# A change to a kernel

A Trainium2 kernel in Tile for eight cores. Each change is traced through the code before it is run; then its result is given, and at the end why.

## The inputs

From the reference program:

~~~python
D_MODEL = 1024
BATCH = 1
SEQ = 1024
DEPTH = 1
SSM_EXPAND = 2
SSM_D_INNER = SSM_EXPAND * D_MODEL
SSM_HEADDIM = 64
SSM_HEADS = SSM_D_INNER // SSM_HEADDIM
SSM_GROUPS = 4
SSM_HEADS_PER_GROUP = SSM_HEADS // SSM_GROUPS
SSM_STATE = 128
SSM_CONV = 4
SSM_CHUNK = 128
SSM_CONV_DIM = SSM_D_INNER + 2 * SSM_GROUPS * SSM_STATE
SSM_DT_MIN = 0.001
SSM_DT_MAX = 0.1
ATTN_HEADS = 16
ATTN_KV_HEADS = 2
ATTN_HEADDIM = 64
ATTN_GROUP = ATTN_HEADS // ATTN_KV_HEADS
WINDOW = 128
REL_BUCKETS = 32
REL_MAX_DIST = 128
D_FF = 2816
FFN_CONV = 3
DEEPNORM_ALPHA = (2.0 * DEPTH) ** 0.25
DEEPNORM_BETA = (8.0 * DEPTH) ** -0.25
LN_EPS = 1e-5
RMS_EPS = 1e-5
Z_COLS = SSM_D_INNER
XBC_COLS = SSM_CONV_DIM
DT_COLS = SSM_HEADS
Q_COLS = ATTN_HEADS * ATTN_HEADDIM
KV_COLS = ATTN_KV_HEADS * ATTN_HEADDIM
GATE_COLS = 2 * D_MODEL
IN_COLS = Z_COLS + XBC_COLS + DT_COLS + Q_COLS + 2 * KV_COLS + GATE_COLS
kernel_name = 'hybrid_ssd_swa_sink_convffn_deepnorm'
~~~

The reference program's inputs, by name, type and shape, before any split over the cores:

~~~text
x: bfloat16 [1, 1024, 1024]
rel_bias: bfloat16 [32, 16]
w_in: bfloat16 [1, 1024, 8480]
b_gate: bfloat16 [1, 2048]
ssm_conv_w: bfloat16 [1, 4, 3072]
ssm_conv_b: bfloat16 [1, 3072]
ssm_dt_bias: bfloat16 [1, 32]
ssm_a_log: bfloat16 [1, 32]
ssm_d: bfloat16 [1, 32]
ssm_norm_w: bfloat16 [1, 2048]
attn_sinks: bfloat16 [1, 16]
w_branch_ssm: bfloat16 [1, 2048, 1024]
w_branch_attn: bfloat16 [1, 1024, 1024]
w_mix_out: bfloat16 [1, 1024, 1024]
ln1_g: bfloat16 [1, 1024]
ln1_b: bfloat16 [1, 1024]
w_up: bfloat16 [1, 1024, 5632]
ffn_conv_w: bfloat16 [1, 3, 5632]
ffn_conv_b: bfloat16 [1, 5632]
w_down: bfloat16 [1, 2816, 1024]
ln2_g: bfloat16 [1, 1024]
ln2_b: bfloat16 [1, 1024]
~~~

## The kernel

This version passes the check below. Parts that the changes do not touch are left out, as marked.

~~~python
import contextlib
import math
import numpy as np
import concourse.bass as bass
from concourse import mybir
from concourse.libnrt import get_dma_mask_from_physical, logical_to_physical_core_id
BF = mybir.dt.bfloat16
F32 = mybir.dt.float32
ACT = mybir.ActivationFunctionType
ALU = mybir.AluOpType
AX = mybir.AxisListType
ds = bass.ds
ALPHA = 2.0 ** 0.25
NEG = -1.0e30
GROUPS = [list(range(8))]
def input_shard_spec():
    c8 = (None, ("core_a", "core_b", "hbm"))
    return {k: c8 for k in ("b_gate", "ssm_norm_w", "ssm_dt_bias", "ssm_a_log", "ssm_d", "attn_sinks", "rel_bias")}
def _bucket(n):
    if n < 16:
        return n
    v = np.float32(np.log(np.float32(n / 16.0))) / np.float32(math.log(128 / 16)) * np.float32(16)
    return min(31, 16 + int(v))
def kernel(tc, ins, outs):
# ... lines 25 to 27 left out
    wv = w_in[0].rearrange("(k p) c -> p k c", p=128)
    with tc.sbuf_pool(name="const", bufs=1) as cp, \
            tc.sbuf_pool(name="big", bufs=1) as bp, \
            tc.psum_pool(name="ps", bufs=1) as pp, \
            tc.tile_pool(name="dr", bufs=1, space=bass.MemoryType.DRAM) as dp:
        KB = 4096
        ph1 = contextlib.ExitStack()
        wp = ph1.enter_context(tc.sbuf_pool(name="first", bufs=2))
        def w1(shape, dt, name):
            return wp.tile(shape, dt, name=name, bufs=1)
        def big(name, shape, off, dt=BF):
            return bp.tile(shape, dt, name=name, offset=off)
        def ps(tag, shape, dt=F32, bufs=None):
            return pp.tile(shape, dt, name=tag, tag=tag, bufs={"mm": 2, "R": 2, "tr": 1, "y": 1, "cs": 1, "sp": 1}[tag])
        def after(dma, inst):
            tc.add_manual_dep(dma.ins, inst.ins.name,
                              mybir.DependencyInfo(mybir.DependencyClass.Sync, mybir.DependencyReason.DATA))
        def mm(o, l, r, start, stop):
            return nc.tensor.matmul(o, lhsT=l, rhs=r, start=start, stop=stop, skip_group_check=True)
        xst = [big(f"xst{i}", [128, 1024], i * 2048) for i in range(8)]
        xT = big("xT", [128, 8, 1024], 4 * KB)
        o = 8 * KB
        w_vd = big("w_vd", [128, 8, 72], o)
        w_q = big("w_q", [128, 8, 128], o + 1152)
        w_kk = big("w_kk", [128, 8, 128], o + 3200)
# ... lines 53 to 63 left out
        qz = big("qz", [128, 2, 1024], o + 24608)
        kk = big("kk", [128, 1024], o + 28704)
        vz = big("vz", [128, 8, 192], o + 30752)
        E_PE, E_DVE, E_ACT, E_SP = (mybir.EngineType.PE, mybir.EngineType.DVE, mybir.EngineType.Activation, mybir.EngineType.SP)
        region = contextlib.ExitStack()
        region.enter_context(tc.manual_schedule(engines={E_PE, E_DVE, E_ACT, E_SP}))
        ident = cp.tile([128, 128], BF, name="ident")
        nc.vector.memset(ident[:], 0.0)
        nc.gpsimd.affine_select(out=ident[:], in_=ident[:], compare_op=ALU.not_equal, fill=1.0, base=0,
                                pattern=[[-1, 128]], channel_multiplier=1)
# ... lines 74 to 79 left out
        rb = cp.tile([32, 2], BF, name="rb")
        nc.scalar.dma_start(out=rb[:], in_=ins["rel_bias"][:, :])
        par = cp.tile([128, 3, 4], BF, name="par")
        for j, nme in enumerate(("ssm_dt_bias", "ssm_a_log", "ssm_d")):
            nc.scalar.dma_start(out=par[:, j, :], in_=ins[nme][:, :].to_broadcast([128, 4]))
        sink = cp.tile([128, 2], BF, name="sink")
        nc.scalar.dma_start(out=sink[:], in_=ins["attn_sinks"][:, :].to_broadcast([128, 2]))
        pid = nc.partition_id()
        grp = pid // 2
        kvh = pid // 4
        bco = grp * 128 + (pid % 2) * 512
        cw, cb_ = ins["ssm_conv_w"], ins["ssm_conv_b"]
        for j, (off, n, p0) in enumerate(((pid * 256, 256, 0), (bco + 2048, 128, 256))):
            nc.gpsimd.dma_start(out=cw5[0:4, p0:p0 + n], in_=cw[0][:, ds(off, n)])
            nc.gpsimd.dma_start(out=cw5[4:5, p0:p0 + n], in_=cb_[:, ds(off, n)])
        nc.gpsimd.dma_start(out=cw5[6:7, 0:256], in_=ins["b_gate"][:, :])
        nc.gpsimd.dma_start(out=cw5[5:6, 0:256], in_=ins["ssm_norm_w"][:, :])
        nc.sync.dma_start(out=w_xs[:], in_=wv[:, :, ds(pid * 256 + 2048, 256)])
        nc.sync.dma_start(out=w_bc[:], in_=wv[:, :, ds(bco + 4096, 128)])
        nc.sync.dma_start(out=w_vd[:, :, 0:64], in_=wv[:, :, ds(kvh * 64 + 6304, 64)])
        nc.sync.dma_start(out=w_vd[:, :, 64:68], in_=wv[:, :, ds(pid * 4 + 5120, 4)])
        for i in range(4, 8):
            nc.sync.dma_start(out=xst[i][:], in_=xr[i])
        nc.sync.dma_start(out=w_q[:], in_=wv[:, :, ds(pid * 128 + 5152, 128)])
        nc.sync.dma_start(out=w_kk[:, :, 0:64], in_=wv[:, :, ds(kvh * 64 + 6176, 64)])
        nc.sync.dma_start(out=w_z[:], in_=wv[:, :, ds(pid * 256, 256)])
        wdma = [nc.sync.dma_start(out=w_g[:], in_=wv[:, :, ds(pid * 256 + 6432, 256)])]
        def wload(dst, src, dep=None):
            d = nc.sync.dma_start(out=dst, in_=src)
            after(d, wdma[-2] if len(wdma) > 1 else wdma[-1])
            if dep is not None:
                after(d, dep)
            wdma.append(d)
        pcol = w1([32, 1], F32, "pcol")
        nc.gpsimd.iota(pcol[:], pattern=[[0, 1]], base=0, channel_multiplier=1, allow_small_or_imprecise_dtypes=True)
        pwarm = ps("cs", [128, 512])
        for _ in range(5):
            mm(pwarm[:], qz[:, 0, 0:128], qz[:, 0, 0:512], True, True)
        cwT = cp.tile([128, 3, 8], F32, name="cwT")
        idx = big("idx", [32, 384], 32 * KB + 0, F32)
        gmask = big("gmask", [128, 384], 32 * KB + 1536, F32)
        gsb = big("gsb", [128, 2, 384], 32 * KB + 3072, BF)
        bias = w1([128, 2, 256], BF, "bias")
        selc = w1([128, 32], BF, "selc")
        upper = big("upper", [128, 128], 32 * KB + 5888, F32)
        lows = big("lows", [128, 128], 32 * KB + 6400, F32)
        ones = big("ones", [128, 128], 32 * KB + 6912, F32)
        ones_b = cp.tile([128, 128], BF, name="ones_b")
        maskb = w1([128, 4, 128], BF, "maskb")
        for t, v in ((selc, 0.0), (upper, 1.0), (lows, 1.0), (maskb, 0.0), (ones, 1.0), (ones_b, 1.0)):
            nc.vector.memset(t[:], v)
        nc.vector.memset(pre[:, :, 0:3], 0.0)
        nc.vector.memset(idx[:], -1.0)
        nc.vector.memset(gmask[:], NEG)
        nc.vector.memset(gmask[:, 128:256], 0.0)
        for base in (0, -32):
            nc.gpsimd.affine_select(out=selc[:], in_=selc[:], compare_op=ALU.not_equal, fill=1.0, base=base,
                                    pattern=[[-1, 32]], channel_multiplier=1)
        nc.gpsimd.affine_select(out=upper[:], in_=upper[:], compare_op=ALU.is_ge, fill=0.0, base=0,
                                pattern=[[1, 128]], channel_multiplier=-1)
        nc.gpsimd.affine_select(out=lows[:], in_=lows[:], compare_op=ALU.is_gt, fill=0.0, base=0,
                                pattern=[[-1, 128]], channel_multiplier=1)
        nc.gpsimd.affine_select(out=maskb[:], in_=maskb[:], compare_op=ALU.is_ge, fill=NEG, base=0,
                                pattern=[[0, 4], [1, 128]], channel_multiplier=-1)
        sel = w1([128, 32, 128], BF, "sel")
        nc.gpsimd.tensor_copy(out=sel[:], in_=selc[:].unsqueeze(2).to_broadcast([128, 32, 128]))
        def bucket_index():
            u = 128
            while u < 256:
                bkt = _bucket(255 - u)
                e = u
                while e < 256 and _bucket(255 - e) == bkt:
                    e += 1
                nc.vector.memset(idx[:, u:e], float(bkt))
                u = e
        region.close()
        region = contextlib.ExitStack()
        region.enter_context(tc.manual_schedule(engines={E_PE, E_DVE, E_ACT}))
        def proj(w, c0, half, done, dep=None):
            p = ps("mm", [128, 512])
            for k in range(8):
                m = mm(p[:], w[:, k, c0:c0 + 128], xT[:, k, half * 512:(half + 1) * 512], k == 0, k == 7)
                if dep is not None:
                    after(m, kept[dep])
                if k == 7:
                    done(p)
                yield
        conv_src = ((w_xs, 0), (w_xs, 128), (w_bc, 0))
        conv_dst = (xsT[:, 0, :], xsT[:, 1, :], bcm[:])
        def pre_proj(b, half):
            def done(p):
                if b == 1:
                    nc.vector.tensor_copy(out=pre[:, b, 3 + half * 512:3 + (half + 1) * 512], in_=p[:])
                else:
                    nc.scalar.copy(out=pre[:, b, 3 + half * 512:3 + (half + 1) * 512], in_=p[:])
            return proj(conv_src[b][0], conv_src[b][1], half, done)
        def conv(b, half, tag="mm"):
            hs = slice(half * 512, (half + 1) * 512)
            pc = ps(tag, [128, 512])
            for j in range(4):
                mm(pc[:], diag[:, b * 4 + j, :], pre[:, b, half * 512 + j:half * 512 + j + 512], j == 0, j == 3)
                if j == 3:
                    th = wp.tile([128, 512], BF, name="th")
                    ch = wp.tile([128, 512], BF, name="ch")
                    nc.scalar.activation(out=th[:], in_=pc[:], func=ACT.Tanh, bias=cwT[:, b, 4:5], scale=1.0)
                    nc.scalar.activation(out=ch[:], in_=pc[:], func=ACT.Identity, bias=cwT[:, b, 4:5], scale=1.0)
                    nc.vector.scalar_tensor_tensor(out=conv_dst[b][:, hs], in0=th[:], scalar=1.0, in1=ch[:], op0=ALU.add, op1=ALU.mult)
                yield
        def proj_q(half):
            hs = slice(half * 512, (half + 1) * 512)
            def done(p):
                nc.vector.tensor_scalar(out=qz[0:64, 0, hs], in0=p[0:64, :], scalar1=0.125, scalar2=None, op0=ALU.mult)
                nc.vector.tensor_scalar(out=qz[64:128, 1, hs], in0=p[64:128, :], scalar1=0.125, scalar2=None, op0=ALU.mult)
            return proj(w_q, 0, half, done)
        def proj_k(half):
            hs = slice(half * 512, (half + 1) * 512)
            def done(p):
                nc.scalar.copy(out=kk[:, hs], in_=p[:])
            return proj(w_kk, 0, half, done)
        def proj_z(b, half):
            hs = slice(half * 512, (half + 1) * 512)
            def done(p):
                th = wp.tile([128, 512], BF, name="th")
                nc.scalar.activation(out=th[:], in_=p[:], func=ACT.Tanh, scale=0.5)
                nc.vector.scalar_tensor_tensor(out=zT[:, b, hs], in0=th[:], scalar=1.0, in1=p[:], op0=ALU.add, op1=ALU.mult)
            return proj(w_z, b * 128, half, done)
        def proj_g(b, half):
            def done(p):
                th = wp.tile([128, 512], BF, name="th")
                nc.scalar.activation(out=th[:], in_=p[:], func=ACT.Tanh, bias=cwT[:, b, 6:7], scale=0.5)
                nc.vector.tensor_scalar(out=gsend[:, half * 4:(half + 1) * 4, b * 128:(b + 1) * 128],
                                        in0=th[:].rearrange("p (c t) -> p c t", t=128), scalar1=0.5, scalar2=0.5, op0=ALU.mult, op1=ALU.add)
            return proj(w_g, b * 128, half, done, ('last', (5, 6, 7, 7)[2 * b + half]))
        def run(g):
            for _ in g:
                pass
        def swap_bc(half):
            hs = slice(half * 512, (half + 1) * 512)
            with tc.collective(replica_groups=GROUPS, shared_outs=[bc[:, :, hs]], sems=1, stream=f"bc{half}") as cc:
                for arm in tc.SwitchCoreId([mybir.EngineType.Pool], n=128):
                    me = arm.logical % 8
                    tr, total = [], 0
                    for r in (me - me % 2, me - me % 2 + 1):
                        phys = logical_to_physical_core_id(arm.logical - me + r)
                        mask = get_dma_mask_from_physical(arm.pa.phys, phys)
                        half_mask = sum(1 << e for e in [e for e in range(16) if mask >> e & 1][(r % 2)::2])
                        tr.append(bass.RemoteDMATransfer(src=bcm[:, hs], dst=bass.Dst(bc[:, me % 2, hs], rid=arm.pa.rid, pnc=phys % 8, write_sem=cc.sems[0].sem),
                                                         dma_engine_mask=half_mask))
                        back = get_dma_mask_from_physical(phys, arm.pa.phys)
                        total += len([e for e in range(16) if back >> e & 1][(me % 2)::2])
                    cc.remote_dma_fused(tr)
                    cc.wait_inc(cc.sems[0], total, acquire=[bc[:, :, hs]])
        def transpose_x(i):
            pt = ps("R", [128, 8, 128], BF)
            for k in range(8):
                nc.tensor.transpose(pt[:, k, :], xst[i][:, k * 128:(k + 1) * 128], ident[:])
            nc.vector.tensor_copy(out=xT[:, 0:5, i * 128:(i + 1) * 128], in_=pt[:, 0:5, :])
            nc.scalar.copy(out=xT[:, 5:8, i * 128:(i + 1) * 128], in_=pt[:, 5:8, :])
        dt = cp.tile([128, 8, 4], F32, name="dt")
        parf = cp.tile([128, 3, 4], F32, name="parf")
        def proj_vd(n):
            p = ps(("y", "sp")[n], [128, 4, 68])
            for i in range(4):
                c = n * 4 + i
                for k in range(8):
                    mm(p[:, i, :], xT[:, k, c * 128:(c + 1) * 128], w_vd[:, k, 0:68], k == 0, k == 7)
            cs = slice(n * 4, n * 4 + 4)
            nc.vector.tensor_copy(out=vz[:, cs, 64:128], in_=p[:, :, 0:64])
            nc.vector.tensor_tensor(out=dt[:, cs, :], in0=p[:, :, 64:68], in1=parf[:, 0, :].unsqueeze(1).to_broadcast([128, 4, 4]), op=ALU.add)
        for i in range(4):
            transpose_x(i)
        xdp = [w1([128, 2, 256], BF, f"xdp{i}") for i in range(2)]
        hp = [w1([128, 2, 256], BF, f"hp{i}") for i in range(3)]
        nc.vector.memset(vz[:], 0.0)
        bucket_index()
        for t in xdp + hp:
            nc.vector.memset(t[:], 0.0)
        run(pre_proj(0, 0))
        run(pre_proj(2, 0))
        rbb = big("rbb", [32, 2, 128], 32 * KB + 5376, BF)
        nc.vector.tensor_copy(out=rbb[:], in_=rb[:].unsqueeze(2).to_broadcast([32, 2, 128]))
        oneh = big("oneh", [32, 384], 32 * KB + 4608, BF)
        nc.vector.tensor_scalar(out=oneh[:], in0=idx[:], scalar1=pcol[:], scalar2=None, op0=ALU.is_equal)
        for i in range(4, 8):
            transpose_x(i)
        pcw = ps("tr", [128, 3, 128], BF)
        for b in range(3):
            nc.tensor.transpose(pcw[:, b, :], cw5[:, b * 128:(b + 1) * 128], ident[:])
        nc.vector.tensor_scalar(out=cwT[:], in0=pcw[:, :, 0:8], scalar1=0.5, scalar2=None, op0=ALU.mult)
        nc.vector.tensor_copy(out=cwT[:, :, 5:6], in_=pcw[:, :, 5:6])
        def make_diag(b):
            for j in range(4):
                nc.vector.tensor_scalar(out=diag[:, b * 4 + j, :], in0=ident[:], scalar1=cwT[:, b, j:j + 1], scalar2=None, op0=ALU.mult)
        make_diag(2)
        nc.vector.tensor_copy(out=parf[:], in_=par[:])
        proj_vd(0)
        proj_vd(1)
        dtf = dt[:].rearrange("p c h -> p (c h)")
        t1 = w1([128, 32], F32, "t1")
        av = w1([128, 4], F32, "av")
        nc.scalar.activation(out=av[:], in_=parf[:, 1, :], func=ACT.Exp)
        nc.vector.scalar_tensor_tensor(out=t1[:], in0=dtf, scalar=-1.0, in1=dtf, op0=ALU.mult, op1=ALU.min)
        nc.scalar.activation(out=t1[:], in_=t1[:], func=ACT.Exp)
        nc.scalar.activation(out=t1[:], in_=t1[:], func=ACT.Ln, bias=1.0, scale=1.0)
        adt = w1([128, 128], F32, "adt")
        nc.vector.memset(adt[:], 0.0)
        make_diag(0)
        make_diag(1)
        scr = dp.tile([2, 49152], BF, name="scr")
        for h in range(2):
            pg = ps("R", [128, 384])
            mm(pg[:], rbb[:, h, :], oneh[:], True, True)
            nc.vector.tensor_tensor(out=gsb[:, h, :], in0=pg[:], in1=gmask[:], op=ALU.add)
            nc.gpsimd.dma_start(out=scr[h, :].rearrange("(q j) -> q j", j=384), in_=gsb[:, h, :])
        for h in range(2):
            bias_in = nc.gpsimd.dma_start(out=bias[:, h, :], in_=scr[h, 127:127 + 383 * 128].rearrange("(q j) -> q j", j=383)[:, 0:256])
        run(pre_proj(1, 0))
        nc.vector.scalar_tensor_tensor(out=dtf, in0=dtf, scalar=0.0, in1=t1[:], op0=ALU.max, op1=ALU.add)
        for k in range(2):
            nc.vector.scalar_tensor_tensor(out=adt[:, k * 32:(k + 1) * 32].rearrange("p (c h) -> p c h", h=4), in0=dt[:], scalar=-1.0,
                                           in1=av[:].unsqueeze(1).to_broadcast([128, 8, 4]), op0=ALU.mult, op1=ALU.mult)
        run(conv(2, 0, "tr"))
        swap_bc(0)
        pa = ps("cs", [128, 192])
        mm(pa[:, 0:128], adt[:], upper[:], True, True)
        mm(pa[:, 128:160], lows[:], adt[:, 0:32], True, True)
        mm(pa[:, 160:192], ones[:], adt[:, 0:32], True, True)
        hl = w1([128, 128], BF, "hl")
        nhl = w1([128, 128], BF, "nhl")
        nc.vector.tensor_copy(out=hl[:], in_=pa[:, 0:128])
        nc.vector.tensor_tensor(out=hl[32:64, :], in0=pa[32:64, 0:128], in1=hl[32:64, :], op=ALU.subtract)
        nc.vector.tensor_scalar(out=nhl[:], in0=hl[:], scalar1=-1.0, scalar2=None, op0=ALU.mult)
        dend = cp.tile([128, 8, 4], F32, name="dend")
        cdec = cp.tile([128, 8, 4], F32, name="cdec")
        nc.scalar.activation(out=dend[:].rearrange("p c h -> p (c h)"), in_=pa[:, 128:160], func=ACT.Exp)
        nc.vector.tensor_tensor(out=dend[:], in0=dend[:], in1=dt[:], op=ALU.mult)
        nc.scalar.activation(out=cdec[:].rearrange("p c h -> p (c h)"), in_=pa[:, 160:192], func=ACT.Exp)
        run(conv(0, 0, "R"))
        run(conv(1, 0, "R"))
        nc.vector.tensor_copy(out=w_kk[:, :, 64:128], in_=w_kk[:, :, 0:64])
        run(proj_q(0))
        run(proj_k(0))
        sinkf = cp.tile([128, 2], F32, name="sinkf")
        nsink = cp.tile([128, 2], F32, name="nsink")
        nc.vector.tensor_copy(out=sinkf[:], in_=sink[:])
        nc.vector.tensor_copy(out=bias[:, :, 0:1], in_=sink[:].unsqueeze(2))
        nc.vector.tensor_scalar(out=nsink[:], in0=sinkf[:], scalar1=-1.0, scalar2=None, op0=ALU.mult)
        dD = w1([128, 2, 128], BF, "dD")
        for h in range(4):
            c0 = (h % 2) * 64
            nc.vector.tensor_scalar(out=dD[:, h // 2, c0:c0 + 64], in0=ident[:, c0:c0 + 64],
                                    scalar1=parf[:, 2, h:h + 1], scalar2=None, op0=ALU.mult)
        ysend = w1([128, 8, 129], F32, "ysend")
        yrecv = cp.tile([128, 8, 129], F32, name="yrecv")
        ysb, yrb = ysend[:].bitcast(BF), yrecv[:].bitcast(BF)
        asend = w1([128, 8, 128], BF, "asend")
        arecv = cp.tile([128, 8, 128], BF, name="arecv")
        gsend = w1([128, 8, 256], BF, "gsend")
        grecv = cp.tile([128, 8, 256], BF, name="grecv")
        hst = w1([128, 4, 64], F32, "hst")
        def pad4(t):
            return t[:].rearrange("p b (h c) -> p (b h) c", c=128)[:, :, 0:64]
        at = {}
        def a1(i):
            lo = 0 if i else 128
            L = ps("R", [128, 2, 256])
            mm(L[:, :, lo:], ident[:], bias[:, :, lo:], True, False)
            for h in range(2):
                if i:
                    mm(L[:, h, 1:], qz[:, h, i * 128:(i + 1) * 128], kk[:, i * 128 - 127:i * 128 + 128], False, h == 1)
                else:
                    mm(L[:, h, lo:], qz[:, h, 0:128], kk[:, 0:128], False, h == 1)
            st = wp.tile([128, 8], F32, name="st_a")
            nc.vector.tensor_reduce(out=st[:, 0:2], in_=L[:, :, lo:], axis=AX.X, op=ALU.max, negate=True)
            if i == 0:
                nc.vector.tensor_tensor(out=st[:, 0:2], in0=st[:, 0:2], in1=nsink[:], op=ALU.min)
                nc.vector.tensor_tensor(out=st[:, 2:4], in0=st[:, 0:2], in1=sinkf[:], op=ALU.add)
            P = wp.tile([128, 2, 256], BF, name="P")
            for h in range(2):
                nc.scalar.activation(out=P[:, h, lo:], in_=L[:, h, lo:], func=ACT.Exp, bias=st[:, h:h + 1], scale=1.0,
                                     accum_out=st[:, 4 + h:5 + h])
            if i == 0:
                nc.scalar.activation(out=st[:, 2:4], in_=st[:, 2:4], func=ACT.Exp)
            else:
                nc.gpsimd.memset(P[:, :, 0:1], 0.0)
            at[i] = (st, P, lo)
        def a1b(i):
            st, P, lo = at[i]
            if i == 0:
                nc.vector.tensor_tensor(out=st[:, 4:6], in0=st[:, 4:6], in1=st[:, 2:4], op=ALU.add)
            nc.vector.reciprocal(out=st[:, 6:8], in_=st[:, 4:6])
            for h in range(2):
                nc.vector.tensor_scalar(out=P[:, h, lo:], in0=P[:, h, lo:], scalar1=st[:, 6 + h:7 + h], scalar2=None, op0=ALU.mult)
        def a2(i):
            st, P, lo = at[i]
            pt = ps("tr", [128, 4, 128], BF)
            for h in range(2):
                for s in range(lo // 128, 2):
                    nc.tensor.transpose(pt[:, s * 2 + h, :], P[:, h, s * 128:(s + 1) * 128], ident[:])
            PT = wp.tile([128, 4, 128], BF, name="PT")
            s0 = (lo // 128) * 2
            nc.scalar.copy(out=PT[:, s0:, :], in_=pt[:, s0:, :])
            at[i] = (PT, lo)
        def a3(i):
            PT, lo = at[i]
            ks = range(lo // 128, 2)
            oT = ps("y", [128, 128])
            n = 0
            tot = 2 * len(ks)
            for s in ks:
                for h in range(2):
                    blk = i - 1 + s
                    mm(oT[:], vz[:, blk, 64 - h * 64:192 - h * 64], PT[:, s * 2 + h, :], n == 0, n == tot - 1)
                    n += 1
            nc.scalar.copy(out=asend[:, i, :], in_=oT[:])
        pcs = ps("cs", [128, 512])
        kept = {}
        def cols(c):
            return slice(c * 128, (c + 1) * 128)
        def s1(c):
            R = ps("R", [128, 4, 128])
            for h in range(4):
                mm(R[:, h, :], sel[:, c * 4 + h, :], hl[:], h == 0, False)
            E = None
            if c:
                E = wp.tile([128, 4, 128], BF, name="E")
                nc.scalar.activation(out=E[:], in_=R[:], func=ACT.Exp)
            kept[c] = [R, E]
        def s1b(c):
            R, E = kept[c]
            mm(R[:], nhl[:], sel[:, c * 4:(c + 1) * 4, :], False, False)
            mm(R[:], ident[:], maskb[:], False, True)
            M = wp.tile([128, 4, 128], BF, name="M")
            nc.scalar.activation(out=M[:], in_=R[:], func=ACT.Exp)
            if c:
                nc.gpsimd.tensor_tensor(out=E[:], in0=E[:], in1=bc[:, 1, cols(c)].unsqueeze(1).to_broadcast([128, 4, 128]), op=ALU.mult)
            kept[c].append(M)
        def s2(c):
            cs = cols(c)
            pt = ps("sp", [128, 3, 128], BF)
            nc.tensor.transpose(pt[:, 2, :], bc[:, 0, cs], ident[:])
            mm(pcs[:, 0:128], bc[:, 0, cs], bc[:, 1, cs], True, True)
            for b in range(2):
                nc.tensor.transpose(pt[:, b, :], xsT[:, b, cs], ident[:])
            bs = None
            if c < 7:
                bs = wp.tile([128, 128], BF, name="bs")
                nc.scalar.copy(out=bs[:], in_=pt[:, 2, :])
            cbs = wp.tile([128, 128], BF, name="cbs")
            nc.scalar.copy(out=cbs[:], in_=pcs[:, 0:128])
            xv = pt[:, 0:2, :].rearrange("p b (h c) -> p (b h) c", c=64)
            xe = None
            if c < 7:
                xe = wp.tile([128, 4, 64], BF, name="xe")
# ... lines 434 to 436 left out
        def s2b(c):
            M, cbs = kept[c][2], kept[c][4]
            nc.vector.tensor_tensor(out=M[:], in0=M[:], in1=cbs[:].unsqueeze(1).to_broadcast([128, 4, 128]), op=ALU.mult)
        def s3(c):
            if c == 7:
                return
            bs, xe = kept[c][3], kept[c][5]
            stp = pcs[:, 128:384].rearrange("p (h c) -> p h c", c=64)
            mm(stp, bs[:], xe[:], True, True)
            if c == 0:
                nc.vector.tensor_copy(out=hst[:], in_=stp)
            else:
                nc.gpsimd.tensor_tensor(out=hst[:], in0=hst[:], in1=cdec[:, c, :].unsqueeze(2).to_broadcast([128, 4, 64]), op=ALU.mult)
                nc.vector.tensor_tensor(out=hst[:], in0=hst[:], in1=stp, op=ALU.add)
            nc.gpsimd.tensor_copy(out=pad4(hp[(c + 1) % 3]), in_=hst[:])
        def s4(c):
            cs = cols(c)
            E, M, xd = kept[c][1], kept[c][2], xdp[c % 2]
            yp = ps("y", [128, 2, 128])
            hv = hp[c % 3]
            for b in range(2):
                mm(yp[:, b, :], dD[:, b, :], xsT[:, b, cs], True, False)
                for h in range(2):
                    kept['last', c] = mm(yp[:, b, :], xd[:, b, h * 64:h * 64 + 128], M[:, b * 2 + h, :], False, c == 0 and h == 1)
                if c:
                    for h in range(2):
                        mm(yp[:, b, :], hv[:, b, h * 64:h * 64 + 128], E[:, b * 2 + h, :], False, h == 1)
            yz = wp.tile([128, 2, 128], BF, name="yz")
            nc.vector.scalar_tensor_tensor(out=yz[:], in0=yp[:], scalar=0.5, in1=zT[:, :, cs], op0=ALU.mult, op1=ALU.mult)
            sq = wp.tile([128, 2, 128], BF, name="sq")
            nc.vector.tensor_tensor(out=sq[:], in0=yz[:], in1=yz[:], op=ALU.mult)
            eng = nc.gpsimd if c < 6 else nc.vector
            for b in range(2):
                eng.tensor_scalar(out=ysb[:, c, b * 128:(b + 1) * 128], in0=yz[:, b, :], scalar1=cwT[:, b, 5:6], scalar2=None, op0=ALU.mult)
            kept[c] = sq
        def s5(c):
            sq = kept[c]
            for b in range(2):
                mm(pcs[:, 384 + c:385 + c], sq[:, b, :], ones_b[:, 0:1], b == 0, b == 1)
            nc.vector.tensor_copy(out=ysend[:, c, 128:129], in_=pcs[:, 384 + c:385 + c])
        def all_to_all(dst, src, stream):
            with tc.collective(replica_groups=GROUPS, shared_outs=[dst[:]], sems=1, stream=stream) as cc:
                cc.remote_dma_broadcast_einops(dst[:], src[:], remote_sem=cc.sems[0], rearrange="R P S F -> S P R F")
                cc.wait_inc(cc.sems[0], 16, acquire=[dst[:]])
        wmx = big("wmx", [128, 8, 1024], 0)
        wmxv = ins["w_mix_out"][0].rearrange("(k p) c -> p k c", p=128)
        wba = big("wba", [128, 8, 1024], 30 * KB)
        wbav = ins["w_branch_attn"][0].rearrange("(k p) c -> p k c", p=128)
        wbs = big("wbs", [128, 16, 1024], 22 * KB)
        wbsv = ins["w_branch_ssm"][0].rearrange("(k p) c -> p k c", p=128)
        xres = cp.tile([128, 1024], BF, name="xres")
# ... lines 488 to 491 left out
        for k in range(0, 8, 2):
            wload(wmx[:, k:k + 2, :], wmxv[:, k:k + 2, :])
        nc.sync.dma_start(out=xres[:], in_=x[0, ds(pid * 128, 128), :])
        wuv = ins["w_up"][0].rearrange("(k p) c -> p k c", p=128)
        wu = []
        wu_slots = [9, 10, 11, 14, 15, 16, 17, 18, 19, 20, 21, 4, 5, 6, 7, 8, 12, 13, 30, 31, 32, 33]
        def load_up(j, dep=None):
            t = big(f"wu{j}", [128, 8, 256], wu_slots[j] * KB)
            c0 = (j // 2) * 256 + (j % 2) * 2816
            wload(t[:], wuv[:, :, c0:c0 + 256], dep)
            wu.append(t)
        def fill_pieces():
            yield from pre_proj(2, 1)
            yield from conv(2, 1)
            swap_bc(1)
            yield from proj_q(1)
            yield from proj_k(1)
            for b in range(2):
                yield from pre_proj(b, 1)
                yield from conv(b, 1)
            for b in range(2):
                yield from proj_z(b, 1)
        queue = fill_pieces()
        def fill(n):
            for _ in range(n):
                next(queue, None)
        region.close()
        run(proj_z(0, 0))
        s1(0)
        s1b(0)
        s2(0)
        a1(0)
        run(proj_z(1, 0))
        a1b(0)
        s2b(0)
# ... lines 527 to 570 left out
        fr = cp.tile([128, 2, 128], BF, name="fr")
# ... lines 572 to 580 left out
        fw = cp.tile([128, 2, 96], F32, name="fw")
        pf = ps("tr", [128, 2, 128], BF)
# ... lines 583 to 585 left out
        dg = cp.tile([128, 11, 3, 128], BF, name="dg")
# ... lines 587 to 591 left out
        for nme in ("ln1_g", "ln1_b"):
            lnb[nme] = wp.tile([128, 1024], BF, name=nme, tag=nme[-2:], bufs=1)
            nc.sync.dma_start(out=lnb[nme][:], in_=ins[nme][:, :].to_broadcast([128, 1024]))
        mhalf = cp.tile([128, 4], F32, name="mhalf")
        nc.gpsimd.memset(mhalf[:], -0.5)
        xa = wp.tile([128, 1024], F32, name="xa", tag="fB", bufs=1)
        nc.scalar.mul(out=xa[:], in_=xres[:], mul=ALPHA)
        manual = contextlib.ExitStack()
        manual.enter_context(tc.manual_schedule(engines={E_PE}))
        pat = [ps("mm", [128, 4, 128]) for _ in range(2)]
        for n in range(2):
            for q in range(4):
                c0 = (n * 4 + q) * 128
                if n == 1 and q == 2:
                    rg = cp.tile([128, 4], F32, name="rg")
# ... lines 607 to 613 left out
                    dgr = wp.tile([128, 4, 128], BF, name="dgr", bufs=1)
                    for g in range(4):
                        nc.vector.tensor_scalar(out=dgr[:, g, :], in0=ident[:], scalar1=rg[:, g:g + 1], scalar2=None, op0=ALU.mult)
                    prr = ps("tr", [128, 4, 128])
# ... lines 618 to 620 left out
        rrow = wp.tile([128, 4, 128], BF, name="rrow", bufs=1)
        nc.scalar.copy(out=rrow[:], in_=prr[:])
        ysc = wp.tile([128, 8, 2, 128], BF, name="ysc", tag="yA", bufs=1)
# ... lines 624 to 626 left out
        pss = [ps("R", [128, 4, 128]) for _ in range(2)]
        mT = wp.tile([128, 8, 128], BF, name="mT", bufs=1)
        for n in range(2):
# ... lines 630 to 632 left out
            ma = wp.tile([128, 4, 128], BF, name="ma")
# ... lines 634 to 638 left out
            ms = wp.tile([128, 4, 128], BF, name="ms")
            nc.vector.tensor_tensor(out=ms[:], in0=pss[n][:], in1=gs[:, ns, :], op=ALU.mult)
            nc.vector.tensor_tensor(out=mT[:, ns, :], in0=ms[:], in1=ma[:], op=ALU.add)
        def layer_stats(bst):
            mv = wp.tile([128, 4], F32, name="mv")
            nc.vector.bn_aggr(out=mv[:, 0:2], in_=bst[:])
            nc.vector.tensor_scalar(out=mv[:, 2:3], in0=mv[:, 1:2], scalar1=1e-5, scalar2=None, op0=ALU.add)
            nc.gpsimd.tensor_tensor(out=mv[:, 2:3], in0=mv[:, 2:3], in1=mhalf[:, 0:1], op=ALU.pow)
            return mv
        r1 = wp.tile([128, 1024], F32, name="r1", tag="fC", bufs=1)
        bst = wp.tile([128, 4, 6], F32, name="bst")
        for n in range(4):
            ns = slice(n * 256, (n + 1) * 256)
            p = ps(("mm", "mm", "y", "sp")[n], [128, 256])
# ... lines 653 to 656 left out
        def keep_warm(n, tag):
            p = ps(tag, [128, 512])
            for _ in range(n):
                mm(p[:], ident[:], wbs[:, 0, 0:512], True, True)
        keep_warm(9, "tr")
        mv = layer_stats(bst)
        xn = wp.tile([128, 1024], BF, name="xn", tag="b2", bufs=1)
# ... lines 664 to 669 left out
        h1T = wp.tile([128, 8, 130], BF, name="h1T", bufs=1)
        for n in range(2):
            pt = ps("R", [128, 4, 128], BF)
# ... lines 673 to 684 left out
        hsend = cp.tile([128, 16], BF, name="hsend")
        hrecv = cp.tile([128, 9, 16], BF, name="hrecv")
        nc.gpsimd.memset(hrecv[:, 0, :], 0.0)
        nc.vector.tensor_copy(out=hsend[:].rearrange("p (k t) -> p k t", t=2), in_=h1T[:, :, 128:130])
        with tc.collective(replica_groups=GROUPS, shared_outs=[hrecv[:, 1:9, :]], sems=1) as cc:
            (sh,) = cc.sems
            cc.remote_dma_broadcast_einops(hrecv[:, 1:9, :], hsend[:], remote_sem=sh, repeat="R p f -> S p R f")
            cc.wait_inc(sh, 16, acquire=[hrecv[:, 1:9, :]])
        halo = nc.vector.tensor_copy(out=h1T[:, :, 0:2], in_=hrecv[:, ds(pid, 1), :].rearrange("p o (k t) -> p (o k) t", t=2))
        h1a = wp.tile([128, 1024], F32, name="h1a", tag="fA", bufs=1)
        nc.gpsimd.tensor_tensor(out=h1a[:], in0=xn[:], in1=lnb["ln1_g"][:], op=ALU.mult)
        nc.gpsimd.tensor_tensor(out=h1a[:], in0=h1a[:], in1=lnb["ln1_b"][:], op=ALU.add)
        for nme in ("ln2_g", "ln2_b"):
            lnb[nme] = wp.tile([128, 1024], BF, name=nme, tag=nme[-2:], bufs=1)
# ... lines 699 to 706 left out
        aT = wp.tile([128, 22, 128], BF, name="aT", tag="yA", bufs=1)
        def up(j, pus):
            for v in range(2):
                pu = ps(("R", "mm", "R", "mm", "tr", "cs")[(2 * j + v) % 6], [128, 2, 130])
                pus[v] = pu
                for b in range(2):
                    for k in range(8):
                        w = wu[2 * j + v][:, k, b * 128:(b + 1) * 128]
                        if j < 2:
                            mm(pu[:, b, 2:130], w, h1T[:, k, 2:130], k == 0, k == 7)
                        else:
                            mm(pu[:, b, :], w, h1T[:, k, :], k == 0, k == 7)
        def up_halo(j, pus):
            for v in range(2):
                for b in range(2):
                    for k in range(8):
                        mm(pus[v][:, b, 0:2], wu[2 * j + v][:, k, b * 128:(b + 1) * 128], h1T[:, k, 0:2], k == 0, k == 7)
        st8 = {}
        def conv_a(j, pus):
            cv = wp.tile([128, 3, 128], F32, name="cv", bufs=3)
            ue = wp.tile([128, 130], BF, name="ue")
# ... lines 728 to 738 left out
        def conv_b(j):
            cv, ue = st8[j]
            pc = ps(("y", "sp")[j % 2], [128, 128])
            for t in range(3):
                mm(pc[:], dg[:, j, t, :], ue[:, t:t + 128], t == 0, t == 2)
            sg = wp.tile([128, 2, 128], F32, name="sg")
            nc.scalar.activation(out=sg[:, 0, :], in_=cv[:, 0, :], func=ACT.Silu)
            blk = 2 * j + 1
            nc.scalar.activation(out=sg[:, 1, :], in_=pc[:], func=ACT.Silu, bias=fw[:, 1, 44 + blk:45 + blk], scale=1.0)
            (nc.gpsimd if j < 9 else nc.vector).tensor_tensor(out=aT[:, 2 * j:2 * j + 2, :], in0=cv[:, 1:3, :], in1=sg[:], op=ALU.mult)
# ... lines 749 to 764 left out
        r2 = wp.tile([128, 1024], F32, name="r2", tag="fB", bufs=1)
        bst = wp.tile([128, 4, 6], F32, name="bst")
# ... lines 767 to 774 left out
        fin = [wp.tile([128, 256], BF, name=f"fin{n}", bufs=1) for n in range(4)]
# ... lines 776 to 781 left out
        with tc.collective(replica_groups=GROUPS, shared_outs=[f[:] for f in fall], sems=4) as cc:
# ... lines 783 to 790 left out
            for n in range(4):
                for arm in tc.SwitchCoreId([mybir.EngineType.Pool], n=128):
                    me = arm.logical % 8
                    base = arm.logical - me
                    if me == 0:
                        total = sum(bin(get_dma_mask_from_physical(logical_to_physical_core_id(base + r), arm.pa.phys)).count("1") for r in range(8))
                        cc.wait_inc(cc.sems[n], total, acquire=[fall[n][:]])
        with tc.If(pid == 0):
          for n in range(4):
# ... lines 800 to 803 left out
~~~

## The check

Each version is built for the chip and then run in the instruction-level simulator with its race detector on. The run must end, and the outputs must be finite and agree with the reference within bounds. A version can fail by a data race, a semaphore race, a deadlock, NaN or inf, wrong values, a read of memory that it has not written, or a refusal by the build. The simulator fills memory that was never written with NaN and refuses most reads of bytes that still belong to an earlier tile. Tile gives a tile its slot at its first write; tiles of one tag take their slots in the order in which the code first writes them, while other ready work may be reordered; a deadlock over slots is found when the kernel is built.

## Change 1, to the kernel above

~~~diff
--- before.py
+++ after.py
@@ -100,8 +100,8 @@
         nc.sync.dma_start(out=w_vd[:, :, 64:68], in_=wv[:, :, ds(pid * 4 + 5120, 4)])
         for i in range(4, 8):
             nc.sync.dma_start(out=xst[i][:], in_=xr[i])
+        nc.sync.dma_start(out=w_kk[:, :, 0:64], in_=wv[:, :, ds(kvh * 64 + 6176, 64)])
         nc.sync.dma_start(out=w_q[:], in_=wv[:, :, ds(pid * 128 + 5152, 128)])
-        nc.sync.dma_start(out=w_kk[:, :, 0:64], in_=wv[:, :, ds(kvh * 64 + 6176, 64)])
         nc.sync.dma_start(out=w_z[:], in_=wv[:, :, ds(pid * 256, 256)])
         wdma = [nc.sync.dma_start(out=w_g[:], in_=wv[:, :, ds(pid * 256 + 6432, 256)])]
         def wload(dst, src, dep=None):
@@ -125,8 +125,7 @@
         lows = big("lows", [128, 128], 32 * KB + 6400, F32)
         ones = big("ones", [128, 128], 32 * KB + 6912, F32)
         ones_b = cp.tile([128, 128], BF, name="ones_b")
-        maskb = w1([128, 4, 128], BF, "maskb")
-        for t, v in ((selc, 0.0), (upper, 1.0), (lows, 1.0), (maskb, 0.0), (ones, 1.0), (ones_b, 1.0)):
+        for t, v in ((selc, 0.0), (upper, 1.0), (lows, 1.0), (ones, 1.0), (ones_b, 1.0)):
             nc.vector.memset(t[:], v)
         nc.vector.memset(pre[:, :, 0:3], 0.0)
         nc.vector.memset(idx[:], -1.0)
@@ -139,8 +138,6 @@
                                 pattern=[[1, 128]], channel_multiplier=-1)
         nc.gpsimd.affine_select(out=lows[:], in_=lows[:], compare_op=ALU.is_gt, fill=0.0, base=0,
                                 pattern=[[-1, 128]], channel_multiplier=1)
-        nc.gpsimd.affine_select(out=maskb[:], in_=maskb[:], compare_op=ALU.is_ge, fill=NEG, base=0,
-                                pattern=[[0, 4], [1, 128]], channel_multiplier=-1)
         sel = w1([128, 32, 128], BF, "sel")
         nc.gpsimd.tensor_copy(out=sel[:], in_=selc[:].unsqueeze(2).to_broadcast([128, 32, 128]))
         def bucket_index():
@@ -191,11 +188,6 @@
                 nc.vector.tensor_scalar(out=qz[0:64, 0, hs], in0=p[0:64, :], scalar1=0.125, scalar2=None, op0=ALU.mult)
                 nc.vector.tensor_scalar(out=qz[64:128, 1, hs], in0=p[64:128, :], scalar1=0.125, scalar2=None, op0=ALU.mult)
             return proj(w_q, 0, half, done)
-        def proj_k(half):
-            hs = slice(half * 512, (half + 1) * 512)
-            def done(p):
-                nc.scalar.copy(out=kk[:, hs], in_=p[:])
-            return proj(w_kk, 0, half, done)
         def proj_z(b, half):
             hs = slice(half * 512, (half + 1) * 512)
             def done(p):
@@ -237,20 +229,48 @@
             nc.scalar.copy(out=xT[:, 5:8, i * 128:(i + 1) * 128], in_=pt[:, 5:8, :])
         dt = cp.tile([128, 8, 4], F32, name="dt")
         parf = cp.tile([128, 3, 4], F32, name="parf")
-        def proj_vd(n):
-            p = ps(("y", "sp")[n], [128, 4, 68])
-            for i in range(4):
-                c = n * 4 + i
+        kown = w1([128, 256], BF, "kown")
+        vown = big("vown", [128, 2, 192], 32 * KB + 7424)
+        q0 = (pid % 4) * 256
+        def proj_kv():
+            p = ps("y", [128, 256])
+            for k in range(8):
+                mm(p[:], w_kk[:, k, :], xT[:, k, ds(q0, 256)], k == 0, k == 7)
+            nc.scalar.copy(out=kown[:], in_=p[:])
+            p = ps("sp", [128, 2, 64])
+            for c in range(2):
                 for k in range(8):
-                    mm(p[:, i, :], xT[:, k, c * 128:(c + 1) * 128], w_vd[:, k, 0:68], k == 0, k == 7)
-            cs = slice(n * 4, n * 4 + 4)
-            nc.vector.tensor_copy(out=vz[:, cs, 64:128], in_=p[:, :, 0:64])
-            nc.vector.tensor_tensor(out=dt[:, cs, :], in0=p[:, :, 64:68], in1=parf[:, 0, :].unsqueeze(1).to_broadcast([128, 4, 4]), op=ALU.add)
+                    mm(p[:, c, :], xT[:, k, ds(q0 + c * 128, 128)], w_vd[:, k, 0:64], k == 0, k == 7)
+            nc.vector.tensor_copy(out=vown[:, :, 64:128], in_=p[:])
+        def swap_kv():
+            with tc.collective(replica_groups=GROUPS, shared_outs=[kk[:], vz[:]], sems=1, stream="kv") as cc:
+                for arm in tc.SwitchCoreId([mybir.EngineType.Pool], n=128):
+                    me = arm.logical % 8
+                    tr, total = [], 0
+                    for r in range(me - me % 4, me - me % 4 + 4):
+                        phys = logical_to_physical_core_id(arm.logical - me + r)
+                        mask = get_dma_mask_from_physical(arm.pa.phys, phys)
+                        engines = [e for e in range(16) if mask >> e & 1]
+                        a, b = me % 4 * 256, me % 4 * 2
+                        for t, (src, dst) in enumerate(((kown[:], kk[:, a:a + 256]), (vown[:], vz[:, b:b + 2, :]))):
+                            tr.append(bass.RemoteDMATransfer(src=src, dst=bass.Dst(dst, rid=arm.pa.rid, pnc=phys % 8, write_sem=cc.sems[0].sem),
+                                                             dma_engine_mask=sum(1 << e for e in engines[2 * (r % 4) + t::8])))
+                        back = get_dma_mask_from_physical(phys, arm.pa.phys)
+                        engines = [e for e in range(16) if back >> e & 1]
+                        total += sum(len(engines[2 * (me % 4) + t::8]) for t in range(2))
+                    cc.remote_dma_fused(tr)
+                    cc.wait_inc(cc.sems[0], total, acquire=[kk[:], vz[:]])
+        def proj_dt():
+            p = ps("tr", [128, 8, 4])
+            for c in range(8):
+                for k in range(8):
+                    mm(p[:, c, :], xT[:, k, c * 128:(c + 1) * 128], w_vd[:, k, 64:68], k == 0, k == 7)
+            nc.vector.tensor_tensor(out=dt[:], in0=p[:], in1=parf[:, 0, :].unsqueeze(1).to_broadcast([128, 8, 4]), op=ALU.add)
         for i in range(4):
             transpose_x(i)
         xdp = [w1([128, 2, 256], BF, f"xdp{i}") for i in range(2)]
         hp = [w1([128, 2, 256], BF, f"hp{i}") for i in range(3)]
-        nc.vector.memset(vz[:], 0.0)
+        nc.vector.memset(vown[:], 0.0)
         bucket_index()
         for t in xdp + hp:
             nc.vector.memset(t[:], 0.0)
@@ -262,6 +282,7 @@
         nc.vector.tensor_scalar(out=oneh[:], in0=idx[:], scalar1=pcol[:], scalar2=None, op0=ALU.is_equal)
         for i in range(4, 8):
             transpose_x(i)
+        nc.vector.tensor_copy(out=w_kk[:, :, 64:128], in_=w_kk[:, :, 0:64])
         pcw = ps("tr", [128, 3, 128], BF)
         for b in range(3):
             nc.tensor.transpose(pcw[:, b, :], cw5[:, b * 128:(b + 1) * 128], ident[:])
@@ -272,8 +293,9 @@
                 nc.vector.tensor_scalar(out=diag[:, b * 4 + j, :], in0=ident[:], scalar1=cwT[:, b, j:j + 1], scalar2=None, op0=ALU.mult)
         make_diag(2)
         nc.vector.tensor_copy(out=parf[:], in_=par[:])
-        proj_vd(0)
-        proj_vd(1)
+        proj_kv()
+        proj_dt()
+        swap_kv()
         dtf = dt[:].rearrange("p c h -> p (c h)")
         t1 = w1([128, 32], F32, "t1")
         av = w1([128, 4], F32, "av")
@@ -316,14 +338,14 @@
         nc.scalar.activation(out=cdec[:].rearrange("p c h -> p (c h)"), in_=pa[:, 160:192], func=ACT.Exp)
         run(conv(0, 0, "R"))
         run(conv(1, 0, "R"))
-        nc.vector.tensor_copy(out=w_kk[:, :, 64:128], in_=w_kk[:, :, 0:64])
         run(proj_q(0))
-        run(proj_k(0))
         sinkf = cp.tile([128, 2], F32, name="sinkf")
         nsink = cp.tile([128, 2], F32, name="nsink")
         nc.vector.tensor_copy(out=sinkf[:], in_=sink[:])
-        nc.vector.tensor_copy(out=bias[:, :, 0:1], in_=sink[:].unsqueeze(2))
         nc.vector.tensor_scalar(out=nsink[:], in0=sinkf[:], scalar1=-1.0, scalar2=None, op0=ALU.mult)
+        lneg = [w1([128, 2, 256], F32, f"lneg{i}") for i in range(2)]
+        for t in lneg:
+            nc.vector.tensor_copy(out=t[:, :, 0:1], in_=nsink[:].unsqueeze(2))
         dD = w1([128, 2, 128], BF, "dD")
         for h in range(4):
             c0 = (h % 2) * 64
@@ -343,20 +365,19 @@
         def a1(i):
             lo = 0 if i else 128
             L = ps("R", [128, 2, 256])
-            mm(L[:, :, lo:], ident[:], bias[:, :, lo:], True, False)
+            j = lo if i == 0 else 1
             for h in range(2):
-                if i:
-                    mm(L[:, h, 1:], qz[:, h, i * 128:(i + 1) * 128], kk[:, i * 128 - 127:i * 128 + 128], False, h == 1)
-                else:
-                    mm(L[:, h, lo:], qz[:, h, 0:128], kk[:, 0:128], False, h == 1)
+                mm(L[:, h, j:], qz[:, h, i * 128:(i + 1) * 128], kk[:, (i - 1) * 128 + j:(i + 1) * 128], h == 0, h == 1)
             st = wp.tile([128, 8], F32, name="st_a")
-            nc.vector.tensor_reduce(out=st[:, 0:2], in_=L[:, :, lo:], axis=AX.X, op=ALU.max, negate=True)
+            Ls = lneg[i % 2]
+            for h in range(2):
+                nc.vector.tensor_tensor_reduce(out=Ls[:, h, j:], in0=L[:, h, j:], in1=bias[:, h, j:], scale=-1.0, scalar=nsink[:, h:h + 1],
+                                               op0=ALU.add, op1=ALU.min, accum_out=st[:, h:h + 1])
             if i == 0:
-                nc.vector.tensor_tensor(out=st[:, 0:2], in0=st[:, 0:2], in1=nsink[:], op=ALU.min)
                 nc.vector.tensor_tensor(out=st[:, 2:4], in0=st[:, 0:2], in1=sinkf[:], op=ALU.add)
             P = wp.tile([128, 2, 256], BF, name="P")
             for h in range(2):
-                nc.scalar.activation(out=P[:, h, lo:], in_=L[:, h, lo:], func=ACT.Exp, bias=st[:, h:h + 1], scale=1.0,
+                nc.scalar.activation(out=P[:, h, lo:], in_=Ls[:, h, lo:], func=ACT.Exp, bias=st[:, h:h + 1], scale=-1.0,
                                      accum_out=st[:, 4 + h:5 + h])
             if i == 0:
                 nc.scalar.activation(out=st[:, 2:4], in_=st[:, 2:4], func=ACT.Exp)
@@ -407,10 +428,11 @@
             kept[c] = [R, E]
         def s1b(c):
             R, E = kept[c]
-            mm(R[:], nhl[:], sel[:, c * 4:(c + 1) * 4, :], False, False)
-            mm(R[:], ident[:], maskb[:], False, True)
+            mm(R[:], nhl[:], sel[:, c * 4:(c + 1) * 4, :], False, True)
             M = wp.tile([128, 4, 128], BF, name="M")
             nc.scalar.activation(out=M[:], in_=R[:], func=ACT.Exp)
+            nc.gpsimd.affine_select(out=M[:], in_=M[:], compare_op=ALU.is_ge, fill=0.0, base=0,
+                                    pattern=[[0, 4], [1, 128]], channel_multiplier=-1)
             if c:
                 nc.gpsimd.tensor_tensor(out=E[:], in0=E[:], in1=bc[:, 1, cols(c)].unsqueeze(1).to_broadcast([128, 4, 128]), op=ALU.mult)
             kept[c].append(M)
@@ -465,9 +487,11 @@
             nc.vector.scalar_tensor_tensor(out=yz[:], in0=yp[:], scalar=0.5, in1=zT[:, :, cs], op0=ALU.mult, op1=ALU.mult)
             sq = wp.tile([128, 2, 128], BF, name="sq")
             nc.vector.tensor_tensor(out=sq[:], in0=yz[:], in1=yz[:], op=ALU.mult)
-            eng = nc.gpsimd if c < 6 else nc.vector
             for b in range(2):
-                eng.tensor_scalar(out=ysb[:, c, b * 128:(b + 1) * 128], in0=yz[:, b, :], scalar1=cwT[:, b, 5:6], scalar2=None, op0=ALU.mult)
+                if b and c < 6:
+                    nc.scalar.activation(out=ysb[:, c, 128:256], in_=yz[:, 1, :], func=ACT.Copy, scale=cwT[:, 1, 5:6])
+                    continue
+                (nc.gpsimd if c < 6 else nc.vector).tensor_scalar(out=ysb[:, c, b * 128:(b + 1) * 128], in0=yz[:, b, :], scalar1=cwT[:, b, 5:6], scalar2=None, op0=ALU.mult)
             kept[c] = sq
         def s5(c):
             sq = kept[c]
@@ -505,7 +529,6 @@
             yield from conv(2, 1)
             swap_bc(1)
             yield from proj_q(1)
-            yield from proj_k(1)
             for b in range(2):
                 yield from pre_proj(b, 1)
                 yield from conv(b, 1)
~~~

### Trace

1. The hunks, in order.
 - The `w_kk` load moves ahead of `w_q` on the SP queue.
 - `maskb`, its memset and its `affine_select` are removed.
 - `proj_k` is removed; it had written `kk`.
 - `proj_vd` becomes `proj_kv` (PSUM tags `y`, `sp`), `swap_kv` (one semaphore, stream `kv`, outputs `kk` and `vz`) and `proj_dt` (tag `tr`). New tiles are `kown` and `vown`; the memset moves from `vz` to `vown`.
 - The copy that doubles `w_kk` moves before `pcw`.
 - `lneg` (two F32 tiles) appears, and the sink write into `bias` column 0 goes.
 - `a1` drops the bias matmul and uses `tensor_tensor_reduce`.
 - `s1b` drops the mask matmul and masks `M` on Pool.
 - `s4` moves one scaling to ScalarE.
 - `proj_k(1)` leaves the fill queue.

2. `w_kk`. The load fills columns 0:64. `w_kk[:, :, 64:128] = w_kk[:, :, 0:64]` now stands before `proj_kv()`, the only reader of all 128 columns. Both halves are written under that name first.

3. Does `proj_kv` read the right tokens? `q0 = (pid % 4) * 256` gives 0, 256, 512, 768; the last slice is 768:1024, inside `xT`'s 1024. V uses `ds(q0 + c * 128, 128)`, up to 896:1024. All eight `transpose_x` calls precede it, and Tile must treat a register offset as covering `xT`. Register offsets already occur in an engine operand, `hrecv[:, ds(pid, 1), :]` on VectorE; here they are on TensorE, as moving and as stationary operand. The Trainium skill speaks of start addresses held in registers without barring TensorE. Legal as far as can be told.

4. PSUM shapes. `y` holds 256 F32 (1 KiB) and `sp` holds 128 F32. `proj_dt` puts 32 F32 in `tr` after `pcw`'s readers. Each `k == 0` clears the whole bank's bits but not its data; as every earlier 8-step group is finished, its sums stay. `parf` is written just before `proj_dt`. No two groups are open at once.

5. `vown`. It is at 32*KB+7424 and takes 2*192*2 = 768 bytes, ending at 32*KB+8192 = 34*KB. `ones` ends at 6912+512 = 7424, so there is no overlap, and `wba` (30*KB to 34*KB) already reached that end. The memset of `vown` precedes the copy into columns 64:128 in DVE order, so all 192 columns are written before the send.

6. Could the `wba` load overwrite `vown` while a send still reads it? `wba` covers these bytes, and its load is in left-out lines. The receiver's `write_sem` alone does not tell the sender about its outgoing reads. Tile records the read of `vown` as an access of the send, and the tile's release depends on all accessors. What `remote_dma_fused` counts as completion of a send is not printed. `bcm` is sent in the same form, but its address and its next writer are not printed. This stays a residual risk.

7. Semaphore totals, core 2. It loops r = 0..3. The send to r uses `engines[2 * (r % 4) + t::8]`; the wait adds, for each peer, `engines[2 * (me % 4) + t::8]` of the reverse mask. Sender r serving receiver 2 takes index 2*2+t, the same entries. With 16 engines in a mask each transfer gets two, so four peers × two transfers × two = 16 increments; with 8 it gets one, so 8. The count agrees for any mask. A mask with fewer than 8 engines would give some transfer none; the mask function is not printed.

8. Destinations. Core 2 writes `kk[:, 512:768]` and `vz[:, 4:6, :]`; core 3 writes 768:1024 and 6:8. Four senders cover 1024 columns and eight blocks exactly. The `vz` zeros formerly from the memset arrive with `vown`. Groups 0–3 and 4–7 match `kvh = pid // 4`. `acquire=[kk[:], vz[:]]` orders the attention reads. Every core issues `kv` before `bc0` in one program, so no order is seen that differs between cores.

9. `a1`, bits. For i=0, j=128: columns 128:256 and `kk[:, 0:128]`. For i=1, j=1: `kk[:, 1:256]`, 255 columns, as before. For i=7: `kk[:, 769:1024]`. h=0 starts and clears the 2 KiB bank; h=1 does not start, finds its columns clear and overwrites. Column 0 of `L` is unwritten for i>0, and the new reader takes `L[:, h, j:]` with j=1, so it is not read.

10. `a1`, values. The output is -(L+bias); the minimum is seeded by `nsink`, giving -max(logits, sink). For i>0 the exponential reads `Ls[:, h, 0:]`, whose column 0 holds `nsink` from the setup copies: exp(sink - max) enters the sum and is then zeroed in P. For i=0 the sink is added through `st[:, 2:4]`, and lo=128 avoids column 0. One tensor input is in PSUM, `L`; `bias` and `Ls` are in SBUF. Equal to the old result, provided the builder scales before the reduction and accepts a pointer seed.

11. Does column 0 of `lneg` survive? Writes start at j=1 or 128, so the sink stays through i=7. Reuse after two blocks is an ordinary tracked write after read.

12. `s1b`. R is started by `sel`/`hl` and now closed by `nhl`/`sel`. For t<s the entry is acs[t]-acs[s], which is positive. Pool replaces it with 0 where t-p<0, the same predicate `maskb` had, by selection and not by product. Can `Exp` overflow before that? It does once 128 steps of dt·A sum above about 88, so a mean dt·A of 0.69 is enough. With dt near `SSM_DT_MAX` = 0.1 that needs A near 7. `ssm_a_log` values are not shown. An inf would be removed from `M` before `s2b`, but it would exist on the way.

13. `M` readers. `affine_select` runs in place on SBUF, legal on Pool; `s2b` multiplies afterwards through the tracked tile. Unmasked entries are unchanged.

14. `s4`. ScalarE `Copy` with scale `cwT[:, 1, 5:6]`, a [128,1] SBUF operand, writes `ysb[:, c, 128:256]`, disjoint from Pool's 0:128 and from F32 column 128 (bf16 256:258). For c=6, 7 VectorE does both, as before.

15. The fill queue is eight pieces shorter; `next(queue, None)` tolerates exhaustion, and `zT` and `xsT` halves come earlier. `proj_g` is not in this queue, so `kept['last', 5]` is not reached sooner.

16. Space in bytes. `big` is 139264. Printed `const` tiles, and beside them `cw5` taken as 768, come to about 24416. Printed `first` tiles come to 32032 single-buffered, with `lneg` 4096 and `kown` 512, plus 16448 double-buffered. The sum is 212160 against about 208 KiB, some 212,800 bytes. Left-out lines may hold more, so the total cannot be closed; about 650 bytes remain by this count.

17. Weighing. Indices, counts, PSUM bits and attention algebra close. What stays open is the possible inf in step 12, space in step 16 and reuse of `vown` in step 6. No printed line makes any of them certain. The riskiest new access is the remote write into `kk` and `vz`, closed by `cc.wait_inc(cc.sems[0], total, acquire=[kk[:], vz[:]])`. The forecast is a pass, with inf on the way as the chief alternative.

Verdict before the run: it passes the check (chance of passing: 56 in 100).

### Result

The version produced NaN or inf.

~~~text
concourse.bass_interp.WorkerFailure: Worker process crashed during simulation: 1 (exit code 1), 3 (exit code 1), 4 (exit code 1), 8 (exit code 1)
Worker 1 raised bass_rust.NonfiniteError: dt.float32@R_1155_set:[[512, 128], [1, 512]]_acted has 83 nonfinite elements, 0.12664794921875%
(The other workers' errors are in this exception's `raised`, and on stderr.)
~~~

## Trying a fix

Step 12 found it: `s1b` runs `Exp` over unmasked `R`, and `affine_select` selects only afterwards. The message names `R`'s 128 by 512 fp32 result; 83 of 65536 is its 0.1266 percent. The exponent must be bounded before `Exp`; restoring `maskb` would need 1024 bytes, a clamp none.

~~~diff
--- before.py
+++ after.py
@@ -430,4 +430,5 @@
             R, E = kept[c]
             mm(R[:], nhl[:], sel[:, c * 4:(c + 1) * 4, :], False, True)
+            nc.vector.tensor_scalar(out=R[:], in0=R[:], scalar1=0.0, scalar2=None, op0=ALU.min)
             M = wp.tile([128, 4, 128], BF, name="M")
             nc.scalar.activation(out=M[:], in_=R[:], func=ACT.Exp)
~~~

Kept entries of `R` are at most zero, apart from rounding, so the minimum with 0 leaves them and bounds every other entry; `Exp` then gives at most 1 and Pool still selects. The clamp writes fp32 in PSUM after the group has closed, takes one PSUM input and needs no space. It adds a VectorE step that Tile orders. Later attention code, the reuse of `vown` and the new reduction may still hide a second fault. Chance of passing: 66 in 100.

The patched version passed the check.

The pass confirms that the unbounded exponent of `M` was the fault and that nothing behind it fails the check; the patched version was not run on a chip. The patch cures the overflow and keeps the select on Pool. It gives up the direct step from the closing matmul to `Exp`: VectorE now rewrites `R` in each `s1b`. A mask term added to `R` before `Exp` is the other place to mend.

## Why change 1 failed

The check's rule decides: a version fails by NaN or inf, and the message shows that an intermediate result counts, even an element that a later select discards. Before the change, `mm(R[:], ident[:], maskb[:], False, True)` put -1e30 into the masked places first, so their exponential was 0. `E` needs no such guard: it is taken before `nhl` is added, when the exponent is not positive.

On a chip the infs would be replaced by `affine_select` before `s2b` reads `M`, so only the checker objects (not run).

The trace in hindsight. Step 12 reached the place: "Can `Exp` overflow before that?", and "it would exist on the way". Step 17 then set this aside because no printed line made it certain.

The example in step 12 holds as arithmetic, but its dt near `SSM_DT_MAX` bounds nothing in the printed code. Here dt is a projection plus `parf[:, 0, :]`, passed through `ACT.Exp`, `bias=1.0` with `ACT.Ln`, then `op0=ALU.max, op1=ALU.add`: a softplus with no cap. A is `ACT.Exp` of `ssm_a_log`, also uncapped. Nothing printed keeps the sum between two columns of a chunk, at most 127 steps, under 88, while the removed `fill=NEG` before `Exp` was the only guard. That asymmetry should have outweighed the doubts about space and reuse. The patched version leaves the reuse of `vown` (step 6) and the space (step 16) as they were, and it passed.

To carry over. When a change moves a causal mask from before an exponential to after it, bound the exponent in the masked half from the code that computes it. If nothing caps it, whether inf appears depends on the data, and a check that tests intermediates fails the change when it does.
